# Startup and tail rework of a fused attention, gMLP and MLP block: finer first loads, warm-up matmuls, a new reciprocal square root, and a reordered final layer norm

A Trainium2 kernel in Tile, reviewed for correctness before it was run.

## The reference

~~~python
import math
import jax, jax.numpy as jnp
from jax import lax
import numpy as np
D_MODEL = 2048
BATCH = 1
SEQ = 256
DEPTH = 1
HEAD_DIM = 128
N_HEADS_A = 8
D_A = N_HEADS_A * HEAD_DIM
DILATION_PATTERNS = ((128, 1), (512, 4), (2048, 16))
N_BUCKETS = 32
MAX_DISTANCE = 2048
CHUNK = 128
N_GROUPS_B = 8
D_GROUP_B = 128
D_B = N_GROUPS_B * D_GROUP_B
D_FF = 4 * D_MODEL
D_IN = 3 * D_A + 2 * D_B + 2 * D_MODEL
SPLITS = tuple(np.cumsum([D_A, D_A, D_A, D_B, D_B, D_MODEL]).tolist())
ALPHA = (2 * DEPTH) ** 0.25
BETA = (8 * DEPTH) ** -0.25
LN_EPS = 1e-5
NEG_INF = -1e30
kernel_name = "hybrid_dilated_attn_gmlp_block"
def layer_norm(x, gain, bias):
    xf = x.astype(jnp.float32)
    mean = jnp.mean(xf, axis=-1, keepdims=True)
    var = jnp.mean(jnp.square(xf - mean), axis=-1, keepdims=True)
    y = (xf - mean) * lax.rsqrt(var + LN_EPS) * gain.astype(jnp.float32) + bias.astype(jnp.float32)
    return y.astype(x.dtype)
def t5_causal_bucket(n):
    max_exact = N_BUCKETS // 2
    nf = jnp.maximum(n, 1).astype(jnp.float32)
    large = max_exact + (jnp.log(nf / max_exact) / math.log(MAX_DISTANCE / max_exact)
                         * (N_BUCKETS - max_exact)).astype(jnp.int32)
    large = jnp.minimum(large, N_BUCKETS - 1)
    return jnp.where(n < max_exact, n, large)
def dilated_window_attention(q, k, v, rel_bias, window, dilation):
    B, S, H, Dh = q.shape
    nb = window // dilation
    L = S // dilation
    nblk = -(-L // nb)
    Lp = nblk * nb
    def to_sub(t):
        t = t.reshape(B, L, dilation, H, Dh).transpose(0, 2, 1, 3, 4)
        t = jnp.pad(t, ((0, 0), (0, 0), (0, Lp - L), (0, 0), (0, 0)))
        return t.reshape(B, dilation, nblk, nb, H, Dh)
    def with_prev(t):
        prev = jnp.concatenate([jnp.zeros_like(t[:, :, :1]), t[:, :, :-1]], axis=2)
        return jnp.concatenate([prev, t], axis=3)
    qs = to_sub(q)
    kw = with_prev(to_sub(k))
    vw = with_prev(to_sub(v))
    scores = jnp.einsum('brnqhd,brnkhd->brnhqk', qs, kw).astype(jnp.float32) * (HEAD_DIM ** -0.5)
    qi = jnp.arange(nb)[:, None]
    kj = jnp.arange(2 * nb)[None, :]
    steps = nb + qi - kj
    band = (steps >= 0) & (steps <= nb)
    blk = jnp.arange(nblk)[:, None, None]
    key_ok = (blk * nb + kj[None] - nb) >= 0
    mask = band[None] & key_ok
    bucket = t5_causal_bucket(jnp.clip(steps, 0, nb) * dilation)
    bias = jnp.transpose(rel_bias[bucket].astype(jnp.float32), (2, 0, 1))
    scores = jnp.where(mask[None, None, :, None], scores + bias[None, None, None], NEG_INF)
    m = jnp.max(scores, axis=-1, keepdims=True)
    p = jnp.exp(scores - m)
    den = jnp.sum(p, axis=-1, keepdims=True)
    out = jnp.einsum('brnhqk,brnkhd->brnqhd', p, vw.astype(jnp.float32))
    den_t = jnp.transpose(den[..., 0], (0, 1, 2, 4, 3))
    out = out / den_t[..., None]
    lse = jnp.transpose(m[..., 0], (0, 1, 2, 4, 3)) + jnp.log(den_t)
    def from_sub(t):
        rest = t.shape[5:]
        t = t.reshape((B, dilation, Lp, H) + rest)[:, :, :L]
        t = jnp.moveaxis(t, 1, 2)
        return t.reshape((B, S, H) + rest)
    return from_sub(out), from_sub(lse)
def token_mixers(x, w_in, rel_bias, ln_v_gain, ln_v_bias, w_spatial, b_spatial,
                 w_proj_a, w_proj_b, w_out):
    B, S, _ = x.shape
    proj = jnp.einsum('bsd,de->bse', x, w_in)
    q, k, v, u, vb, ga, gb = jnp.split(proj, SPLITS, axis=-1)
    q = q.reshape(B, S, N_HEADS_A, HEAD_DIM)
    k = k.reshape(B, S, N_HEADS_A, HEAD_DIM)
    v = v.reshape(B, S, N_HEADS_A, HEAD_DIM)
    outs, lses = [], []
    for window, dilation in DILATION_PATTERNS:
        o, l = dilated_window_attention(q, k, v, rel_bias, window, dilation)
        outs.append(o)
        lses.append(l)
    mix_w = jax.nn.softmax(jnp.stack(lses, axis=0), axis=0)
    attn = jnp.sum(mix_w[..., None] * jnp.stack(outs, axis=0), axis=0)
    attn = attn.astype(x.dtype).reshape(B, S, D_A)
    u = jax.nn.gelu(u)
    vb = layer_norm(jax.nn.gelu(vb), ln_v_gain, ln_v_bias)
    nc = S // CHUNK
    vr = vb.reshape(B, nc, CHUNK, N_GROUPS_B, D_GROUP_B)
    causal = jnp.tril(jnp.ones((CHUNK, CHUNK), dtype=bool))
    ws = jnp.where(causal[None], w_spatial, 0.0).astype(vr.dtype)
    z = jnp.einsum('gij,bcjgd->bcigd', ws, vr) + jnp.transpose(b_spatial)[None, None, :, :, None]
    gmlp = (u.reshape(B, nc, CHUNK, N_GROUPS_B, D_GROUP_B) * z).reshape(B, S, D_B)
    y_a = jnp.einsum('bse,ed->bsd', attn, w_proj_a)
    y_b = jnp.einsum('bse,ed->bsd', gmlp, w_proj_b)
    merged = jax.nn.sigmoid(ga) * y_a + jax.nn.sigmoid(gb) * y_b
    return jnp.einsum('bsd,de->bse', merged, w_out)
def squared_relu_mlp(h, w_ff1, b_ff1, w_ff2, b_ff2):
    a = jnp.square(jax.nn.relu(jnp.einsum('bsd,df->bsf', h, w_ff1) + b_ff1))
    return jnp.einsum('bsf,fd->bsd', a, w_ff2) + b_ff2
def setup_inputs(seed: int = 0) -> dict:
    key = jax.random.key(seed)
    ks = jax.random.split(key, 20)
    nrm = jax.random.normal
    f32 = jnp.float32
    x = nrm(ks[0], (BATCH, SEQ, D_MODEL), f32)
    col_scale = jnp.concatenate([
        jnp.ones((2 * D_A,), f32),
        BETA * jnp.ones((D_A,), f32),
        jnp.ones((2 * D_B + 2 * D_MODEL,), f32)]) * (D_MODEL ** -0.5)
    w_in = nrm(ks[1], (DEPTH, D_MODEL, D_IN), f32) * col_scale
    rel_bias = 0.1 * nrm(ks[2], (N_BUCKETS, N_HEADS_A), f32)
    ln_v_gain = 1.0 + 0.01 * nrm(ks[3], (DEPTH, D_B), f32)
    ln_v_bias = 0.01 * nrm(ks[4], (DEPTH, D_B), f32)
    w_spatial = nrm(ks[5], (DEPTH, N_GROUPS_B, CHUNK, CHUNK), f32) * (CHUNK ** -0.5)
    b_spatial = 1.0 + 0.01 * nrm(ks[6], (DEPTH, N_GROUPS_B, CHUNK), f32)
    w_proj_a = nrm(ks[7], (DEPTH, D_A, D_MODEL), f32) * (D_A ** -0.5) * BETA
    w_proj_b = nrm(ks[8], (DEPTH, D_B, D_MODEL), f32) * (D_B ** -0.5) * BETA
    w_out = nrm(ks[9], (DEPTH, D_MODEL, D_MODEL), f32) * (D_MODEL ** -0.5) * BETA
    ln1_gain = 1.0 + 0.01 * nrm(ks[10], (DEPTH, D_MODEL), f32)
    ln1_bias = 0.01 * nrm(ks[11], (DEPTH, D_MODEL), f32)
    w_ff1 = nrm(ks[12], (DEPTH, D_MODEL, D_FF), f32) * (D_MODEL ** -0.5) * BETA
    b_ff1 = 0.01 * nrm(ks[13], (DEPTH, D_FF), f32)
    w_ff2 = nrm(ks[14], (DEPTH, D_FF, D_MODEL), f32) * (D_FF ** -0.5) * BETA
    b_ff2 = 0.01 * nrm(ks[15], (DEPTH, D_MODEL), f32)
    ln2_gain = 1.0 + 0.01 * nrm(ks[16], (DEPTH, D_MODEL), f32)
    ln2_bias = 0.01 * nrm(ks[17], (DEPTH, D_MODEL), f32)
    return {"x": x, "w_in": w_in, "rel_bias": rel_bias, "ln_v_gain": ln_v_gain,
            "ln_v_bias": ln_v_bias, "w_spatial": w_spatial, "b_spatial": b_spatial,
            "w_proj_a": w_proj_a, "w_proj_b": w_proj_b, "w_out": w_out,
            "ln1_gain": ln1_gain, "ln1_bias": ln1_bias, "w_ff1": w_ff1, "b_ff1": b_ff1,
            "w_ff2": w_ff2, "b_ff2": b_ff2, "ln2_gain": ln2_gain, "ln2_bias": ln2_bias}
def reference(x, w_in, rel_bias, ln_v_gain, ln_v_bias, w_spatial, b_spatial,
              w_proj_a, w_proj_b, w_out, ln1_gain, ln1_bias, w_ff1, b_ff1,
              w_ff2, b_ff2, ln2_gain, ln2_bias):
    h = x
    for layer in range(DEPTH):
        mix = token_mixers(h, w_in[layer], rel_bias, ln_v_gain[layer], ln_v_bias[layer],
                           w_spatial[layer], b_spatial[layer], w_proj_a[layer],
                           w_proj_b[layer], w_out[layer])
        h = layer_norm(ALPHA * h + mix, ln1_gain[layer], ln1_bias[layer])
        ff = squared_relu_mlp(h, w_ff1[layer], b_ff1[layer], w_ff2[layer], b_ff2[layer])
        h = layer_norm(ALPHA * h + ff, ln2_gain[layer], ln2_bias[layer])
    return h
_first_inputs = setup_inputs
def setup_inputs(seed=0):
    import zlib
    import numpy as np
    out = dict(_first_inputs(seed))
    spreads = {}
    factors = {'rel_bias': 200.0,
     'ln_v_gain': 200.0,
     'ln_v_bias': 200.0,
     'b_spatial': 200.0,
     'ln1_gain': 148.31,
     'ln1_bias': 149.97,
     'b_ff1': 88.874,
     'b_ff2': 200.0,
     'ln2_gain': 195.594,
     'ln2_bias': 190.496,
     'w_proj_a': 6.112}
    for name, (base, spread) in spreads.items():
        noise = np.random.default_rng([zlib.crc32(name.encode()), seed]).standard_normal(out[name].shape)
        drawn = base * np.exp(spread * noise) if base else spread * noise
        out[name] = __import__('jax').numpy.asarray(drawn.astype(out[name].dtype))
    for name, factor in factors.items():
        out[name] = (out[name] * factor).astype(out[name].dtype)
    return out
_narrow_inputs = setup_inputs
def setup_inputs(seed=0):
    out = dict(_narrow_inputs(seed))
    wider = {'ln_v_gain': 10.56,
     'ln_v_bias': 10.43,
     'b_spatial': 6.78,
     'ln1_gain': 5.58,
     'ln1_bias': 5.58,
     'b_ff1': 5.54,
     'b_ff2': 12.0,
     'ln2_gain': 6.53,
     'ln2_bias': 6.53}
    for name, times in wider.items():
        mean = out[name].mean()
        out[name] = (mean + times * (out[name] - mean)).astype(out[name].dtype)
    return out
_drawn_inputs = setup_inputs
def setup_inputs(seed=0):
    import zlib
    import numpy as np
    out = dict(_drawn_inputs(seed))
    spreads = {}
    factors = {'b_ff2': 8.0}
    for name, (base, spread) in spreads.items():
        noise = np.random.default_rng([zlib.crc32(name.encode()), seed]).standard_normal(out[name].shape)
        drawn = base * np.exp(spread * noise) if base else spread * noise
        out[name] = __import__('jax').numpy.asarray(drawn.astype(out[name].dtype))
    for name, factor in factors.items():
        out[name] = (out[name] * factor).astype(out[name].dtype)
    return out
~~~

## The kernel before

This version passed the check below.

~~~python
import math
from contextlib import ExitStack
import numpy as np
import concourse.bass as bass
import concourse.tile as tile
from concourse import mybir
from concourse.masks import make_identity
from concourse._compat import with_exitstack
F32 = mybir.dt.float32
F32R = mybir.dt.float32r
I32 = mybir.dt.int32
AF = mybir.ActivationFunctionType
ALU = mybir.AluOpType
AX = mybir.AxisListType
P = 128
S = 256
NT = S // P
D = 2048
H = 8
DH = 128
DA = H * DH
G = 8
DB = G * 128
FF = 4 * D
CW = 512
KC = 4
KH = 2
NRAW = 3
RING = tuple(f"R{i}" for i in range(6))
LOOK = len(RING) - 1
NCT = CW // P
NBUCKET = 32
MAXDIST = 2048
ALPHA = 2.0 ** 0.25
EPS = 1e-5
NEG = -1e30
SCALE = DH ** -0.5
PATTERNS = ((128, 1), (512, 4), (2048, 16))
MAGIC = 0x5F3759DF
def shape_constants():
    m = np.arange(384)
    n = 255 - m
    nf = np.maximum(n, 1).astype(np.float32)
    ex = NBUCKET // 2
    large = ex + (np.log(nf / np.float32(ex)) / np.float32(math.log(MAXDIST / ex))
                  * np.float32(NBUCKET - ex)).astype(np.int32)
    bucket = np.where(n < ex, np.maximum(n, 0), np.minimum(large, NBUCKET - 1))
    def count(k):
        return sum(((k >= 0) & (k % d == 0) & (k <= w)).astype(np.float32) for w, d in PATTERNS)
    oh = np.zeros((P, 384), np.float32)
    oh[bucket, m] = 1.0
    oh[NBUCKET] = np.where(count(n) > 0, 0.0, NEG)
    mult = count(128 + np.arange(P)[:, None] - np.arange(256)[None, :])
    return oh, mult.astype(np.float32)
@with_exitstack
def block_kernel(ctx: ExitStack, tc: tile.TileContext, xT, x, w_in, rel_bias, lnv_g, lnv_b, wsT, b_sp,
                 w_pa, w_pb, w_out, ln1_g, ln1_b, ln1_gT, ln1_bT, w_ff1, b_ff1, w_ff2, b_ff2, ln2_g, ln2_b,
                 c_oh, c_mult, out):
    nc = tc.nc
    big = ctx.enter_context(tc.tile_pool(name="big", bufs=1))
    raws = ctx.enter_context(tc.tile_pool(name="raws", bufs=NRAW))
    work = ctx.enter_context(tc.tile_pool(name="work", bufs=2))
    small = ctx.enter_context(tc.tile_pool(name="small", bufs=2))
    dram = ctx.enter_context(tc.tile_pool(name="dram", bufs=1, space=bass.MemoryType.DRAM))
    ps = ctx.enter_context(tc.tile_pool(name="ps", bufs=6, space=bass.MemoryType.PSUM))
    psx = ctx.enter_context(tc.tile_pool(name="psx", bufs=2, space=bass.MemoryType.PSUM))
    ctx.enter_context(tc.manual_schedule())
    def f32(ap):
        return ap.bitcast(F32)
    def bcast(src, n, off=0):
        return bass.AP(tensor=src.tensor, offset=src.offset + off, ap=[[0, P], [1, n]])
    def hilo(hi, lo, src):
        nc.scalar.activation(hi, src, AF.Copy)
        nc.vector.tensor_tensor(lo, src, f32(hi), op=ALU.subtract)
    chunks, pieces, steps = [], [], []
    raw_t, load_with, split_with, load_post = {}, {}, {}, {}
    free = []
    state = dict(split=0)
    class Group:
        def __init__(self, src, col, nk, act, mode, evac, row=0, tags=(), sub=None, after=None):
            self.src, self.col, self.nk, self.act, self.mode, self.evac = src, col, nk, act, mode, evac
            self.row, self.tags, self.sub, self.after = row, tags, sub or nc.vector, after
            self.p = {}
    def add_pieces(g, sizes=None, cs=None):
        out = []
        for c in cs or range(g.nk // KC):
            r0 = g.row + c * KC * P
            chunks.append(g.src[r0:r0 + KC * P, g.col:g.col + CW].rearrange("(k p) n -> p k n", p=P))
            k0 = 0
            for n in (sizes or {}).get(c, (KH,) * (KC // KH)):
                out.append(len(pieces))
                pieces.append(dict(g=g, chunk=len(chunks) - 1, k0=k0, k=c * KC + k0, n=n, last=k0 + n == KC, uses=0))
                k0 += n
        return out
    def add_step(piece, part, first=False, last=False):
        pieces[piece]["uses"] += 1
        steps.append((piece, part, first, last))
        return len(steps) - 1
    def add_group(g, sizes=None):
        hs = add_pieces(g, sizes)
        for h in hs:
            add_step(h, "all", h == hs[0], h == hs[-1])
    def issue_load(j):
        if j >= len(chunks):
            return
        raw_t[j] = raws.tile([P, KC, CW], F32, name="raw")
        parts = [(h["k0"], h["n"]) for h in pieces if h["chunk"] == j] if j == 0 else [(0, KC)]
        for k0, n in parts:
            nc.sync.dma_start(raw_t[j][:, k0:k0 + n, :], chunks[j][:, k0:k0 + n, :])
            if j in load_with:
                load_with[j](k0, n)
    def emit_splits():
        while state["split"] < len(pieces):
            h = pieces[state["split"]]
            tags = h["g"].tags
            tag = next((t for t in free if t in tags), None) or next((t for t in free if t in RING), None)
            if tag is None:
                return
            free.remove(tag)
            if h["chunk"] in split_with:
                split_with[h["chunk"]](h["k0"], h["n"])
            n = h["n"]
            t = big.tile([P, 2, KH, CW], F32R, name="w2", tag=tag)
            h["tag"], h["hi"], h["lo"] = tag, t[:, 0, :n, :], t[:, 1, :n, :]
            sl = raw_t[h["chunk"]][:, h["k0"]:h["k0"] + n, :]
            if h["g"].sub is nc.gpsimd:
                nc.vector.tensor_copy(h["hi"], sl)
            else:
                nc.scalar.activation(h["hi"], sl, AF.Copy)
            h["g"].sub.tensor_tensor(h["lo"], sl, f32(h["hi"]), op=ALU.subtract)
            state["split"] += 1
            if h["last"]:
                issue_load(h["chunk"] + NRAW)
                for f in load_post.pop(h["chunk"], []):
                    f()
    def bank(g, i):
        if i not in g.p:
            g.p[i] = ps.tile([P, CW], F32, name="mm")
        return g.p[i]
    def run_step(s):
        piece, part, first, last = steps[s]
        h = pieces[piece]
        g, n, k0 = h["g"], h["n"], h["k"]
        hi, lo = h["hi"], h["lo"]
        if g.mode == "as":
            toks = range(NT) if part == "all" else [part]
            for i in toks:
                t, cs = (i[0], slice(i[1] * S, (i[1] + 1) * S)) if isinstance(i, tuple) else (i, slice(0, CW))
                p = bank(g, i)[:, cs]
                for kk in range(n):
                    av = g.act(k0 + kk)
                    ah, al = av[:, t * P:(t + 1) * P], av[:, S + t * P:S + (t + 1) * P]
                    nc.tensor.matmul(p, ah, hi[:, kk, cs], start=first and kk == 0, stop=False)
                    nc.tensor.matmul(p, ah, lo[:, kk, cs], start=False, stop=False)
                    nc.tensor.matmul(p, al, hi[:, kk, cs], start=False, stop=last and kk == n - 1)
        else:
            toks = {"lo01": (0, 1), "lo23": (2, 3)}.get(part, range(NCT))
            for ot in toks:
                p = bank(g, ot)
                ws_ = slice(ot * P, (ot + 1) * P)
                for kk in range(n):
                    av = g.act(k0 + kk)
                    st, en = first and kk == 0, last and kk == n - 1
                    if part == "all":
                        nc.tensor.matmul(p, hi[:, kk, ws_], av, start=st, stop=False)
                    if part in ("all", "lo01", "lo23"):
                        nc.tensor.matmul(p[:, :S], lo[:, kk, ws_], av[:, :S], start=False, stop=en)
                    if part in (0, 1):
                        ts = slice(part * P, (part + 1) * P)
                        nc.tensor.matmul(p.rearrange("p (a t) -> p a t", a=2)[:, :, ts], hi[:, kk, ws_],
                                         av.rearrange("p (a t) -> p a t", a=2)[:, :, ts], start=st, stop=False)
        h["uses"] -= 1
        if h["uses"] == 0:
            free.append(h["tag"])
        if last:
            for i in toks:
                g.evac(i, g.p.pop(i))
            if g.after and not g.p:
                g.after()
    later, rounds = [], []
    def halves(p, bias=None):
        t = work.tile([P, S], F32, name="half", tag="half", bufs=3)
        if bias is None:
            nc.scalar.activation(t, p[:, S:], AF.Copy)
        else:
            nc.scalar.activation(t, p[:, S:], AF.Identity, bias=bias)
        s = work.tile([P, S], F32, name="sum", tag="sum", bufs=7)
        nc.vector.tensor_tensor(s, p[:, :S], t, op=ALU.add)
        return s
    def quads(name, tags):
        return [big.tile([P, 4, 2 * S], F32R, name=f"{name}{i}", tag=t) for i, t in enumerate(tags)]
    xs = quads("xs", [f"S1{i}" for i in range(4)])
    qT = big.tile([P, H, S], F32, name="qT", tag="A0")
    kT = big.tile([P, H, S], F32, name="kT", tag="A1")
    vN = big.tile([P, NT, DA], F32, name="vN", tag="A2")
    Bt = big.tile([P, H, S], F32, name="Bt", tag="A3")
    attnT = quads("attnT", ["A4", "A5"])
    vb = big.tile([P, NT, DB], F32, name="vb", tag="S5")
    lnv = big.tile([P, 2, DB], F32, name="lnv", tag="S6")
    wb = big.tile([P, 2, G, P], F32, name="wb", tag="W")
    ws, bsp = wb[:, 0], wb[:, 1]
    mult = big.tile([P, S], F32, name="mult")
    ident = big.tile([P, P], F32, name="ident")
    bff1 = big.tile([P, FF // P], F32, name="bff1")
    gb1 = big.tile([P, 2, D // P], F32, name="gb1")
    tiles = {}
    def bias_rows():
        rb = work.tile([P, P], F32, name="rb", tag="pt")
        oh = work.tile([P, 384], F32, name="oh", tag="e")
        nc.gpsimd.memset(rb, 0.0)
        nc.gpsimd.memset(rb[NBUCKET:NBUCKET + 1, :H], 1.0)
        nc.sync.dma_start(rb[:NBUCKET, :H], rel_bias)
        nc.sync.dma_start(oh, c_oh)
        tiles["rb"], tiles["oh"] = rb, oh
    def bias_toeplitz():
        pr = psx.tile([P, CW], F32, name="aux")
        nc.tensor.matmul(pr[:, :384], tiles["rb"], tiles["oh"], start=True, stop=True)
        rows = work.tile([H, 384], F32, name="rows", tag="s")
        nc.scalar.activation(rows, pr[:H, :384], AF.Copy)
        scr = dram.tile([H, P, 384], F32, name="scr")
        nc.gpsimd.dma_start(scr, rows[:, None, :].to_broadcast([H, P, 384]))
        base = scr[:, :, :]
        nc.gpsimd.dma_start(Bt, bass.AP(tensor=base.tensor, offset=base.offset + P - 1,
                                        ap=[[383, P], [P * 384, H], [1, S]]))
    att = {}
    def attn_scores(h):
        p = psx.tile([P, CW], F32, name="aux")
        nc.tensor.matmul(p[:, :P], qT[:, h, :P], kT[:, h, :P], start=True, stop=True)
        nc.tensor.matmul(p[:, P:P + S], qT[:, h, P:], kT[:, h, :], start=True, stop=True)
        s = work.tile([P, P + S], F32, name="s", tag="s")
        ng = small.tile([P, NT], F32, name="ng")
        den = small.tile([P, NT], F32, name="den")
        for t, (sl, bt) in enumerate(((slice(0, P), Bt[:, h, P:]), (slice(P, P + S), Bt[:, h, :]))):
            nc.vector.scalar_tensor_tensor(s[:, sl], p[:, sl], SCALE, bt, op0=ALU.mult, op1=ALU.add)
            nc.vector.tensor_reduce(ng[:, t:t + 1], s[:, sl], axis=AX.X, op=ALU.max, negate=True)
        e = work.tile([P, P + S], F32, name="e", tag="e")
        for t, (sl, mu) in enumerate(((slice(0, P), mult[:, P:]), (slice(P, P + S), mult))):
            nc.scalar.activation(e[:, sl], s[:, sl], AF.Exp, bias=ng[:, t:t + 1])
            nc.vector.scalar_tensor_tensor(s[:, sl], e[:, sl], 1.0, mu, op0=ALU.mult, op1=ALU.mult,
                                           accum_out=den[:, t:t + 1])
        rec = small.tile([P, NT], F32, name="rec")
        nc.vector.reciprocal(rec, den)
        for t, sl in enumerate((slice(0, P), slice(P, P + S))):
            nc.vector.tensor_scalar(e[:, sl], s[:, sl], rec[:, t:t + 1], None, op0=ALU.mult)
        att[h] = e
    def attn_transpose(h):
        e = att[h]
        p = psx.tile([P, CW], F32, name="aux")
        for c in range(3):
            nc.tensor.transpose(p[:, c * P:(c + 1) * P], e[:, c * P:(c + 1) * P], ident)
        pt = work.tile([P, P + S], F32, name="pt", tag="pt")
        nc.scalar.activation(pt, p[:, :P + S], AF.Copy)
        att[h] = pt
    def attn_values(h):
        pt = att.pop(h)
        p = psx.tile([P, CW], F32, name="aux")
        nc.tensor.matmul(p[:, :S], vN[:, 0, h * DH:(h + 1) * DH], pt[:, :S], start=True, stop=False)
        nc.tensor.matmul(p[:, P:S], vN[:, 1, h * DH:(h + 1) * DH], pt[:, S:], start=False, stop=True)
        d = attnT[h // 4][:, h % 4, :]
        hilo(d[:, :S], d[:, S:], p[:, :S])
    def rsqrt(var, n):
        v = small.tile([P, n], F32, name="rv")
        hv = small.tile([P, n], F32, name="rh")
        y = small.tile([P, n], F32, name="ry")
        t = small.tile([P, n], F32, name="rt")
        nc.vector.tensor_scalar(v, var, EPS, None, op0=ALU.add)
        nc.vector.tensor_scalar(y.bitcast(I32), v.bitcast(I32), 1, None, op0=ALU.arith_shift_right)
        nc.vector.tensor_scalar(hv, v, -0.5, None, op0=ALU.mult)
        nc.vector.tensor_scalar(y.bitcast(I32), y.bitcast(I32), -1.0, float(MAGIC), op0=ALU.mult, op1=ALU.add)
        for _ in range(3):
            if n == 1:
                nc.vector.scalar_tensor_tensor(t, y, hv, y, op0=ALU.mult, op1=ALU.mult)
            else:
                nc.vector.tensor_tensor(t, y, y, op=ALU.mult)
                nc.vector.tensor_tensor(t, t, hv, op=ALU.mult)
            nc.vector.scalar_tensor_tensor(y, t, 1.5, y, op0=ALU.add, op1=ALU.mult)
        return y
    def ln_stats(t):
        mv = small.tile([P, 2], F32, name="mv", bufs=4)
        nc.vector.bn_aggr(mv, tiles["st"][:, t, :, :].rearrange("p a b -> p (a b)"))
        tiles["mv", t], tiles["r", t] = mv, rsqrt(mv[:, 1:2], 1)
    def ln_v_stats():
        st = tiles["vst"]
        mv = small.tile([P, NT, 2], F32, name="mvv")
        for t in range(NT):
            nc.vector.bn_aggr(mv[:, t, :], st[:, t, :, :].rearrange("p a b -> p (a b)"))
        tiles["vmv"], tiles["vr"] = mv, rsqrt(mv[:, :, 1], NT)
    def ln_v(t, c):
        mv, r = tiles["vmv"], tiles["vr"]
        sl = slice(c * CW, (c + 1) * CW)
        nc.vector.scalar_tensor_tensor(vb[:, t, sl], vb[:, t, sl], mv[:, t, 0:1], lnv[:, 0, sl],
                                       op0=ALU.subtract, op1=ALU.mult)
        nc.vector.scalar_tensor_tensor(vb[:, t, sl], vb[:, t, sl], r[:, t:t + 1], lnv[:, 1, sl],
                                       op0=ALU.mult, op1=ALU.add)
    def gmlp(g):
        uT = tiles["uT"]
        if g == 0:
            tiles["gmlpT"] = quads("gmlpT", ["S40", "S41"])
        p = psx.tile([P, CW], F32, name="aux")
        for c in range(NT):
            nc.tensor.matmul(p[:, c * P:(c + 1) * P], vb[:, c, g * P:(g + 1) * P], ws[:, g, :],
                             start=True, stop=True)
        z = work.tile([P, NT, P], F32, name="z", tag="half", bufs=3)
        nc.vector.tensor_tensor(z, p[:, :S].rearrange("p (c i) -> p c i", c=NT),
                                bsp[:, g:g + 1, :].to_broadcast([P, NT, P]), op=ALU.add)
        zz = work.tile([P, S], F32, name="zz", tag="sum", bufs=7)
        nc.vector.tensor_tensor(zz, z.rearrange("p c i -> p (c i)"), uT[:, g, :], op=ALU.mult)
        d = tiles["gmlpT"][g // 4][:, g % 4, :]
        rounds.append((hilo, d[:, :S], d[:, S:], zz))
    def ev_qk(dst, base):
        def ev(ot, p):
            t = work.tile([P, S], F32, name="half", tag="half", bufs=3)
            nc.scalar.activation(t, p[:, S:], AF.Copy)
            nc.vector.tensor_tensor(dst[:, base + ot, :], p[:, :S], t, op=ALU.add)
        return ev
    def ev_v(base):
        def ev(ot, p):
            nc.scalar.activation(vN[:, ot, base:base + CW], p, AF.Copy)
        return ev
    def ev_vb(c):
        def ev(ot, p):
            if c == 0 and ot == 0:
                tiles["vst"] = small.tile([P, NT, 2, 6], F32, name="vst", bufs=1)
            d = vb[:, ot, c * CW:(c + 1) * CW]
            nc.scalar.activation(d, p, AF.Gelu_apprx_tanh)
            nc.vector.bn_stats(tiles["vst"][:, ot, c, :], d)
        return ev
    def ev_u(base):
        def fin(ot, s):
            if base + ot == 0:
                tiles["uT"] = big.tile([P, G, S], F32, name="uT", tag="S6")
            nc.scalar.activation(tiles["uT"][:, base + ot, :], s, AF.Gelu_apprx_tanh)
        def ev(ot, p):
            later.append((fin, ot, halves(p)))
        return ev
    def ev_gate(w, g):
        def fin(ot, s):
            if w == 0 and ot == 0:
                tiles["G", g] = big.tile([P, 2, NCT, S], F32, name="gate", tag=f"A{g}")
            nc.scalar.activation(tiles["G", g][:, w, ot, :], s, AF.Sigmoid)
        def ev(ot, p):
            later.append((fin, ot, halves(p)))
        return ev
    def ev_ya(g):
        def fin(ot, s):
            gt = tiles["G", g]
            nc.vector.tensor_tensor(gt[:, 0, ot, :], gt[:, 0, ot, :], s, op=ALU.mult)
        def ev(ot, p):
            later.append((fin, ot, halves(p)))
        return ev
    def ev_yb(g):
        def fin(ot, s):
            if g == 0 and ot == 0:
                tiles["merged"] = quads("merged", [f"S1{i}" for i in range(4)])
            gt, d = tiles["G", g], tiles["merged"][g][:, ot, :]
            nc.vector.tensor_tensor(s, s, gt[:, 1, ot, :], op=ALU.mult)
            nc.vector.tensor_tensor(s, s, gt[:, 0, ot, :], op=ALU.add)
            rounds.append((hilo, d[:, :S], d[:, S:], s))
        def ev(ot, p):
            later.append((fin, ot, halves(p)))
        return ev
    def start_residual():
        for t in range(NT):
            tiles["y", t] = big.tile([P, D], F32, name="y", tag=f"S4{t}")
            nc.gpsimd.dma_start(tiles["y", t], x[t * P:(t + 1) * P, :])
        tiles["st"] = small.tile([P, NT, 4, 6], F32, name="st")
    def ev_out(c):
        def ev(t, p):
            y = tiles["y", t][:, c * CW:(c + 1) * CW]
            nc.vector.scalar_tensor_tensor(y, y, ALPHA, p, op0=ALU.mult, op1=ALU.add)
            nc.vector.bn_stats(tiles["st"][:, t, c, :], y)
            if c == 3:
                ln_stats(t)
                normalise(t, 0)
        return ev
    def normalise(t, c):
        z = tiles["y", t][:, c * CW:(c + 1) * CW]
        if c == 0:
            nc.vector.tensor_scalar(z, z, tiles["mv", t][:, 0:1], tiles["r", t], op0=ALU.subtract, op1=ALU.mult)
            neg = tiles["neg", t] = small.tile([P, 1], F32, name="neg")
            nc.vector.scalar_tensor_tensor(neg, tiles["mv", t][:, 0:1], -1.0, tiles["r", t], op0=ALU.mult, op1=ALU.mult)
        else:
            nc.scalar.activation(z, z, AF.Identity, bias=tiles["neg", t], scale=tiles["r", t])
    def ln1_part(t, c):
        if t == 0 and c == 0:
            tiles["hT"] = quads("hT", ["S5", "A4", "A5", "W"])
        p = psx.tile([P, CW], F32, name="aux")
        for kk in range(4):
            k = c * 4 + kk
            nc.tensor.transpose(p[:, kk * P:(kk + 1) * P], tiles["y", t][:, k * P:(k + 1) * P], ident)
        if c < 3:
            normalise(t, c + 1)
        for e in range(2):
            hf = work.tile([P, 2, P], F32, name="hf", tag="se"[e])
            for kk in range(2):
                k = c * 4 + 2 * e + kk
                src, gn, bn = p[:, (2 * e + kk) * P:(2 * e + kk + 1) * P], gb1[:, 0, k:k + 1], gb1[:, 1, k:k + 1]
                if e:
                    nc.vector.tensor_scalar(hf[:, kk, :], src, gn, bn, op0=ALU.mult, op1=ALU.add)
                else:
                    nc.scalar.activation(hf[:, kk, :], src, AF.Identity, bias=bn, scale=gn)
            d = tiles["hT"][c][:, 2 * e:2 * e + 2, :]
            hi, lo = d[:, :, t * P:(t + 1) * P], d[:, :, S + t * P:S + (t + 1) * P]
            if e:
                nc.vector.tensor_copy(hi, hf)
            else:
                nc.scalar.activation(hi, hf, AF.Copy)
            nc.vector.tensor_tensor(lo, hf, f32(hi), op=ALU.subtract)
    def load_wide(key, src, tag):
        tiles[key] = big.tile([P, D], F32, name="wide", tag=tag)
        nc.gpsimd.dma_start(tiles[key], bcast(src, D))
    def residual2(c, part):
        sl = slice(c * CW, (c + 1) * CW)
        bb = tiles["b_ff2"][:, sl]
        if part == 0:
            nc.vector.scalar_tensor_tensor(bb, tiles["ln1_b"][:, sl], ALPHA, bb, op0=ALU.mult, op1=ALU.add)
        else:
            y = tiles["y", part - 1][:, sl]
            nc.vector.scalar_tensor_tensor(y, y, ALPHA, tiles["ln1_g"][:, sl], op0=ALU.mult, op1=ALU.mult)
            nc.vector.tensor_tensor(y, y, bb, op=ALU.add)
    def ev_ff1(f):
        def fin(ot, s):
            if ot == 0:
                tiles["a", f] = big.tile([P, NCT, 2 * S], F32R, name="a", tag=f"A{f % 4}")
            a = tiles["a", f]
            q = work.tile([P, S], F32, name="sq", tag="sum", bufs=7)
            nc.vector.scalar_tensor_tensor(q, s, 0.0, s, op0=ALU.max, op1=ALU.mult)
            rounds.append((hilo, a[:, ot, :S], a[:, ot, S:], q))
        def ev(ot, p):
            k = f * NCT + ot
            later.append((fin, ot, halves(p, bff1[:, k:k + 1])))
        return ev
    NB = FF // 1024
    def ev_ff2(blk, c):
        def ev(i, p):
            t, half = i if isinstance(i, tuple) else (i, None)
            y = tiles["y", t][:, c * CW:(c + 1) * CW]
            if blk == NB - 1 and c == 0:
                tiles["st2", t] = small.tile([P, 8, 6], F32, name="st2")
            if half is None:
                nc.vector.tensor_tensor(y, y, p, op=ALU.add)
            else:
                ys = y[:, half * S:(half + 1) * S]
                nc.vector.tensor_tensor(ys, ys, p[:, half * S:(half + 1) * S], op=ALU.add)
            if blk == NB - 1:
                for e in range(2) if half is None else (half,):
                    nc.vector.bn_stats(tiles["st2", t][:, 2 * c + e, :], y[:, e * S:(e + 1) * S])
                if c == 3 and half in (None, 1):
                    ln2(t)
        return ev
    def ln2(t):
        gn, bn, y = tiles["ln2_g"], tiles["ln2_b"], tiles["y", t]
        cs = [slice(c * CW, (c + 1) * CW) for c in range(4)]
        mv = small.tile([P, 2], F32, name="mv", bufs=4)
        nc.vector.bn_aggr(mv, tiles["st2", t].rearrange("p a b -> p (a b)"))
        neg = small.tile([P, 1], F32, name="neg")
        nc.vector.tensor_scalar(neg, mv[:, 0:1], -1.0, None, op0=ALU.mult)
        for c in (3, 2):
            nc.scalar.activation(y[:, cs[c]], y[:, cs[c]], AF.Identity, bias=neg)
            nc.gpsimd.tensor_tensor(y[:, cs[c]], y[:, cs[c]], gn[:, cs[c]], op=ALU.mult)
        r = rsqrt(mv[:, 1:2], 1)
        nc.scalar.activation(y[:, cs[3]], y[:, cs[3]], AF.Copy, scale=r)
        nc.gpsimd.tensor_tensor(y[:, cs[3]], y[:, cs[3]], bn[:, cs[3]], op=ALU.add)
        rows = out[t * P:(t + 1) * P, :]
        nc.scalar.dma_start(rows[:, cs[3]], y[:, cs[3]])
        for c, parts in ((0, 1), (2, 1), (1, 2)):
            if c < 2:
                nc.vector.scalar_tensor_tensor(y[:, cs[c]], y[:, cs[c]], mv[:, 0:1], gn[:, cs[c]],
                                               op0=ALU.subtract, op1=ALU.mult)
            w = CW // parts
            for k in range(parts):
                sl = slice(c * CW + k * w, c * CW + (k + 1) * w)
                nc.vector.scalar_tensor_tensor(y[:, sl], y[:, sl], r, bn[:, sl], op0=ALU.mult, op1=ALU.add)
                nc.sync.dma_start(rows[:, sl], y[:, sl])
    def quad(key):
        return lambda k: tiles[key][k // 4][:, k % 4, :]
    tiles["xs"], tiles["attnT"] = xs, attnT
    actx = quad("xs")
    side = {}
    def at(s, f, *a):
        side.setdefault(s, []).append((f, a))
    o_q, o_k, o_v = 0, DA, 2 * DA
    o_u, o_vb, o_ga, o_gb = 3 * DA, 3 * DA + DB, 3 * DA + 2 * DB, 3 * DA + 2 * DB + D
    gs = [Group(w_in, o_v + i * CW, 16, actx, "as", ev_v(i * CW)) for i in range(2)]
    for c in range(4):
        for g in gs:
            hs = add_pieces(g, {0: (1,) * KC} if g is gs[0] else None, (c,))
            for h in hs:
                add_step(h, "all", c == 0 and h == hs[0], c == 3 and h == hs[-1])
    for i in range(2):
        add_group(Group(w_in, o_q + i * CW, 16, actx, "ws", ev_qk(qT, i * NCT)))
    for i in range(2):
        add_group(Group(w_in, o_k + i * CW, 16, actx, "ws", ev_qk(kT, i * NCT)))
    at(len(steps) - 10, bias_toeplitz)
    s_att = len(steps)
    for h in range(H):
        at(s_att + 1 + 2 * h, attn_scores, h)
        at(s_att + 4 + 2 * h, attn_transpose, h)
        at(s_att + 6 + 2 * h, attn_values, h)
    for i in range(2):
        add_group(Group(w_in, o_vb + i * CW, 16, actx, "as", ev_vb(i)))
    at(len(steps), ln_v_stats)
    for i in range(4):
        at(len(steps) + 1 + i, ln_v, i % 2, i // 2)
    for i in range(2):
        add_group(Group(w_in, o_u + i * CW, 16, actx, "ws", ev_u(i * NCT)))
    for g in range(G):
        at(len(steps) + 3 + 2 * g, gmlp, g)
    for i in range(4):
        add_group(Group(w_in, o_ga + i * CW, 16, actx, "ws", ev_gate(0, i)))
    for i in range(4):
        add_group(Group(w_in, o_gb + i * CW, 16, actx, "ws", ev_gate(1, i)))
    for i in range(4):
        add_group(Group(w_pa, i * CW, 8, quad("attnT"), "ws", ev_ya(i)))
        add_group(Group(w_pb, i * CW, 8, quad("gmlpT"), "ws", ev_yb(i), after=start_residual if i == 3 else None))
    for i in range(3):
        add_group(Group(w_out, i * CW, 16, quad("merged"), "as", ev_out(i)))
    spare = ("A0", "A1", "A2", "A3", "S6")
    wide = tuple(f"S1{i}" for i in range(4))
    at(len(steps), free.extend, spare)
    g = Group(w_out, 3 * CW, 16, quad("merged"), "as", ev_out(3), tags=spare)
    hs = add_pieces(g)
    for t in range(NT):
        for h in hs:
            s = add_step(h, t, h == hs[0], h == hs[-1])
        for c in range(4):
            at((s + 4 + c + (c == 3) if t == 0 else s + 5 + c), ln1_part, t, c)
    at(s + 9, free.extend, wide)
    g = Group(w_ff1, 0, 16, quad("hT"), "ws", ev_ff1(0), tags=spare, sub=nc.gpsimd)
    hs = add_pieces(g)
    for part in (0, 1, "lo01", "lo23"):
        for h in hs:
            s = add_step(h, part, part == 0 and h == hs[0], part not in (0, 1) and h == hs[-1])
    at(s + 1, load_wide, "ln2_b", ln2_b, "S6")
    def ff1(f):
        add_group(Group(w_ff1, f * CW, 16, quad("hT"), "ws", ev_ff1(f), tags=wide if f == 1 else ()))
    def ff2(blk, c):
        return Group(w_ff2, c * CW, 8, lambda k: tiles["a", 2 * blk + k // NCT][:, k % NCT, :], "as",
                     ev_ff2(blk, c), row=blk * 1024, tags=("A4", "A5", "W") if blk == NB - 1 else ())
    ff1(1)
    for key, src, tag in (("b_ff2", b_ff2, "S10"), ("ln1_b", ln1_b, "S11"), ("ln1_g", ln1_g, "S12"),
                          ("ln2_g", ln2_g, "S13")):
        at(len(steps) - 1, load_wide, key, src, tag)
    for i in range(4):
        for j in range(3):
            at(len(steps) + 4 + 3 * i + j, residual2, i, j)
    for b in range(1, NB):
        ff1(2 * b)
        ff1(2 * b + 1)
        if b == NB - 1:
            at(len(steps), free.extend, ("A4", "A5", "W"))
        for c in range(4):
            add_group(ff2(b - 1, c))
    for c in range(2):
        add_group(ff2(NB - 1, c))
    gs = [ff2(NB - 1, c) for c in range(2, 4)]
    hss = [add_pieces(g) for g in gs]
    for part, hs in ((0, hss[0]), (0, hss[1]), (1, hss[0]), ((1, 0), hss[1]), ((1, 1), hss[1])):
        for h in hs:
            add_step(h, part, h == hs[0], h == hs[-1])
    xr = xT.rearrange("(k p) s -> p k s", p=P)
    xraw = [big.tile([P, 8, S], F32, name="xraw", tag=f"S4{i}") for i in range(2)]
    def load_x(c):
        def f(k0, n):
            k = (c % 2) * 4 + k0
            nc.sync.dma_start(xraw[c // 2][:, k:k + n, :], xr[:, c * 4 + k0:c * 4 + k0 + n, :])
        return f
    def split_x(c):
        def f(k0, n):
            if c == 0:
                ks = [(k0, n)]
            else:
                ks = [(0, KC)] if k0 == 0 else []
            for k, m in ks:
                src = xraw[c // 2][:, (c % 2) * 4 + k:(c % 2) * 4 + k + m, :]
                hi, lo = xs[c][:, k:k + m, :S], xs[c][:, k:k + m, S:]
                nc.vector.tensor_copy(hi, src)
                nc.vector.tensor_tensor(lo, src, f32(hi), op=ALU.subtract)
        return f
    load_with.update({2 * c: load_x(c) for c in range(4)})
    split_with.update({2 * c: split_x(c) for c in range(4)})
    free.extend(RING)
    for j in range(NRAW):
        issue_load(j)
    make_identity(nc, ident)
    wide_loads = [(lnv[:, i, :], bcast(s, DB)) for i, s in enumerate((lnv_g, lnv_b))]
    wide_loads += [(ws, wsT), (bsp.rearrange("p g i -> p (g i)"), bcast(b_sp, DB)), (bff1, b_ff1),
                   (gb1[:, 0, :], ln1_gT), (gb1[:, 1, :], ln1_bT), (mult, c_mult)]
    for i, (d, s) in enumerate(wide_loads):
        load_post[7 + i] = [lambda d=d, s=s: nc.sync.dma_start(d, s)]
    load_post[6] = [bias_rows]
    def mask_spatial():
        nc.gpsimd.affine_select(ws, ws, pattern=[[0, G], [1, P]], compare_op=ALU.is_ge, fill=0.0,
                                base=0, channel_multiplier=-1)
    at(s_att, mask_spatial)
    for s in range(len(steps)):
        for f, a in side.get(s, []):
            if f == free.extend:
                f(*a)
        emit_splits()
        for _ in range(len(rounds)):
            f, *a = rounds.pop(0)
            f(*a)
        for _ in range(1 + (len(later) > 4) if later else 0):
            f, *a = later.pop(0)
            f(*a)
        run_step(s)
        for f, a in side.get(s, []):
            if f != free.extend:
                f(*a)
_OUTS = [((S, D), 'float32')]
def kernel(**inputs):
    import concourse.bacc as _bacc
    from concourse.bass_utils import run_bass_kernel_spmd as _run
    a = {k: np.asarray(v) for k, v in inputs.items()}
    oh, mult = shape_constants()
    c = np.ascontiguousarray
    feeds = [
        ("xT", c(a["x"][0].T)), ("x", c(a["x"][0])), ("w_in", c(a["w_in"][0])), ("rel_bias", c(a["rel_bias"])),
        ("lnv_g", c(a["ln_v_gain"][0])), ("lnv_b", c(a["ln_v_bias"][0])),
        ("wsT", c(a["w_spatial"][0].transpose(2, 0, 1))), ("b_sp", c(a["b_spatial"][0].reshape(-1))),
        ("w_pa", c(a["w_proj_a"][0])), ("w_pb", c(a["w_proj_b"][0])), ("w_out", c(a["w_out"][0])),
        ("ln1_g", c(a["ln1_gain"][0])), ("ln1_b", c(a["ln1_bias"][0])),
        ("ln1_gT", c(a["ln1_gain"][0].reshape(D // P, P).T)), ("ln1_bT", c(a["ln1_bias"][0].reshape(D // P, P).T)),
        ("w_ff1", c(a["w_ff1"][0])), ("b_ff1", c(a["b_ff1"][0].reshape(FF // P, P).T)),
        ("w_ff2", c(a["w_ff2"][0])), ("b_ff2", c(a["b_ff2"][0])),
        ("ln2_g", c(a["ln2_gain"][0])), ("ln2_b", c(a["ln2_bias"][0])),
        ("c_oh", oh), ("c_mult", mult),
    ]
    nc = _bacc.Bacc("TRN2", target_bir_lowering=False, num_devices=1, dynamic_dma_scratch_size=8192)
    arrays, args = {}, []
    for name, v in feeds:
        arrays[f"in_{name}_dram"] = v
        args.append(nc.dram_tensor(f"in_{name}_dram", v.shape, mybir.dt.from_np(v.dtype), kind="ExternalInput").ap())
    args.append(nc.dram_tensor("out_0_dram", (S, D), F32, kind="ExternalOutput").ap())
    with tile.TileContext(nc) as tc:
        block_kernel(tc, *args)
    r = _run(nc, [arrays], core_ids=[0])
    return r.results[0]["out_0_dram"].reshape(1, S, D)
~~~

## The change

The change shortens the start and the end of the kernel. The first four weight chunks arrive in smaller DMAs, the first x pieces come through the ACT queue, six identity matmuls wake the PE, and single-row-block steps run every high-part product before the low-part ones. In the last feed-forward block, token tile 0 is finished for all three remaining column groups before token tile 1, so its layer norm overlaps the rest; three extra slots hold the twelve weight pieces this needs. For token tile 1, the reciprocal square root moves to GpSimd, and two column blocks are scaled and shifted on the PE with a diagonal matrix and a bias preloaded in PSUM.

~~~diff
--- before.py
+++ after.py
@@ -28,8 +28,9 @@
 NRAW = 3
 RING = tuple(f"R{i}" for i in range(6))
 LOOK = len(RING) - 1
 NCT = CW // P
+WARM = 6
 NBUCKET = 32
 MAXDIST = 2048
 ALPHA = 2.0 ** 0.25
 EPS = 1e-5
@@ -103,9 +104,9 @@
     def issue_load(j):
         if j >= len(chunks):
             return
         raw_t[j] = raws.tile([P, KC, CW], F32, name="raw")
-        parts = [(h["k0"], h["n"]) for h in pieces if h["chunk"] == j] if j == 0 else [(0, KC)]
+        parts = [(h["k0"], h["n"]) for h in pieces if h["chunk"] == j] if j < 4 else [(0, KC)]
         for k0, n in parts:
             nc.sync.dma_start(raw_t[j][:, k0:k0 + n, :], chunks[j][:, k0:k0 + n, :])
             if j in load_with:
                 load_with[j](k0, n)
@@ -143,9 +144,18 @@
         g, n, k0 = h["g"], h["n"], h["k"]
         hi, lo = h["hi"], h["lo"]
         if g.mode == "as":
             toks = range(NT) if part == "all" else [part]
-            for i in toks:
+            if n == 1:
+                ps_ = [bank(g, i) for i in toks]
+                av = g.act(k0)
+                a = [[av[:, e * S + i * P:e * S + (i + 1) * P] for e in range(2)] for i in toks]
+                for i in toks:
+                    nc.tensor.matmul(ps_[i], a[i][0], hi[:, 0], start=first, stop=False)
+                    nc.tensor.matmul(ps_[i], a[i][1], hi[:, 0], start=False, stop=False)
+                for i in toks:
+                    nc.tensor.matmul(ps_[i], a[i][0], lo[:, 0], start=False, stop=False)
+            for i in toks if n > 1 else ():
                 t, cs = (i[0], slice(i[1] * S, (i[1] + 1) * S)) if isinstance(i, tuple) else (i, slice(0, CW))
                 p = bank(g, i)[:, cs]
                 for kk in range(n):
                     av = g.act(k0 + kk)
@@ -257,24 +267,25 @@
         nc.tensor.matmul(p[:, :S], vN[:, 0, h * DH:(h + 1) * DH], pt[:, :S], start=True, stop=False)
         nc.tensor.matmul(p[:, P:S], vN[:, 1, h * DH:(h + 1) * DH], pt[:, S:], start=False, stop=True)
         d = attnT[h // 4][:, h % 4, :]
         hilo(d[:, :S], d[:, S:], p[:, :S])
-    def rsqrt(var, n):
+    def rsqrt(var, n, eng=None):
+        eng = eng or nc.vector
         v = small.tile([P, n], F32, name="rv")
         hv = small.tile([P, n], F32, name="rh")
         y = small.tile([P, n], F32, name="ry")
         t = small.tile([P, n], F32, name="rt")
-        nc.vector.tensor_scalar(v, var, EPS, None, op0=ALU.add)
-        nc.vector.tensor_scalar(y.bitcast(I32), v.bitcast(I32), 1, None, op0=ALU.arith_shift_right)
-        nc.vector.tensor_scalar(hv, v, -0.5, None, op0=ALU.mult)
-        nc.vector.tensor_scalar(y.bitcast(I32), y.bitcast(I32), -1.0, float(MAGIC), op0=ALU.mult, op1=ALU.add)
+        eng.tensor_scalar(v, var, EPS, None, op0=ALU.add)
+        eng.tensor_scalar(hv, var, EPS, -0.5, op0=ALU.add, op1=ALU.mult)
+        eng.tensor_scalar(y.bitcast(I32), v.bitcast(I32), -0.5, float(MAGIC), op0=ALU.mult, op1=ALU.add)
         for _ in range(3):
             if n == 1:
-                nc.vector.scalar_tensor_tensor(t, y, hv, y, op0=ALU.mult, op1=ALU.mult)
+                eng.tensor_scalar(t, y, hv, y, op0=ALU.mult, op1=ALU.mult)
+                eng.tensor_scalar(y, t, 1.5, y, op0=ALU.add, op1=ALU.mult)
             else:
-                nc.vector.tensor_tensor(t, y, y, op=ALU.mult)
-                nc.vector.tensor_tensor(t, t, hv, op=ALU.mult)
-            nc.vector.scalar_tensor_tensor(y, t, 1.5, y, op0=ALU.add, op1=ALU.mult)
+                eng.tensor_tensor(t, y, y, op=ALU.mult)
+                eng.tensor_tensor(t, t, hv, op=ALU.mult)
+                eng.scalar_tensor_tensor(y, t, 1.5, y, op0=ALU.add, op1=ALU.mult)
         return y
     def ln_stats(t):
         mv = small.tile([P, 2], F32, name="mv", bufs=4)
         nc.vector.bn_aggr(mv, tiles["st"][:, t, :, :].rearrange("p a b -> p (a b)"))
@@ -430,8 +441,9 @@
             k = f * NCT + ot
             later.append((fin, ot, halves(p, bff1[:, k:k + 1])))
         return ev
     NB = FF // 1024
+    LATE = ("A4", "A5", "W", "S10", "S11", "S12")
     def ev_ff2(blk, c):
         def ev(i, p):
             t, half = i if isinstance(i, tuple) else (i, None)
             y = tiles["y", t][:, c * CW:(c + 1) * CW]
@@ -445,34 +457,51 @@
             if blk == NB - 1:
                 for e in range(2) if half is None else (half,):
                     nc.vector.bn_stats(tiles["st2", t][:, 2 * c + e, :], y[:, e * S:(e + 1) * S])
                 if c == 3 and half in (None, 1):
-                    ln2(t)
-        return ev
-    def ln2(t):
-        gn, bn, y = tiles["ln2_g"], tiles["ln2_b"], tiles["y", t]
-        cs = [slice(c * CW, (c + 1) * CW) for c in range(4)]
+                    (ln2_last if t == NT - 1 else ln2_stats)(t)
+        return ev
+    def ln2_stats(t):
         mv = small.tile([P, 2], F32, name="mv", bufs=4)
         nc.vector.bn_aggr(mv, tiles["st2", t].rearrange("p a b -> p (a b)"))
-        neg = small.tile([P, 1], F32, name="neg")
-        nc.vector.tensor_scalar(neg, mv[:, 0:1], -1.0, None, op0=ALU.mult)
+        tiles["mv2", t], tiles["r2", t] = mv, rsqrt(mv[:, 1:2], 1)
+    def ln2_scale(t, c):
+        sl = slice(c * CW, (c + 1) * CW)
+        z = tiles["y", t][:, sl]
+        nc.vector.scalar_tensor_tensor(z, z, tiles["mv2", t][:, 0:1], tiles["ln2_g"][:, sl],
+                                       op0=ALU.subtract, op1=ALU.mult)
+    def ln2_shift(t, c, parts=1):
+        w = CW // parts
+        for k in range(parts):
+            sl = slice(c * CW + k * w, c * CW + (k + 1) * w)
+            z = tiles["y", t][:, sl]
+            nc.vector.scalar_tensor_tensor(z, z, tiles["r2", t], tiles["ln2_b"][:, sl], op0=ALU.mult, op1=ALU.add)
+            nc.sync.dma_start(out[t * P:(t + 1) * P, sl], z)
+    def ln2_block(t, c):
+        ln2_scale(t, c)
+        ln2_shift(t, c)
+    def ln2_last(t):
+        mv = small.tile([P, 2], F32, name="mv", bufs=4)
+        nc.vector.bn_aggr(mv, tiles["st2", t].rearrange("p a b -> p (a b)"))
+        tiles["mv2", t] = mv
+        r = tiles["r2", t] = rsqrt(mv[:, 1:2], 1, nc.gpsimd)
+        pb = {}
         for c in (3, 2):
-            nc.scalar.activation(y[:, cs[c]], y[:, cs[c]], AF.Identity, bias=neg)
-            nc.gpsimd.tensor_tensor(y[:, cs[c]], y[:, cs[c]], gn[:, cs[c]], op=ALU.mult)
-        r = rsqrt(mv[:, 1:2], 1)
-        nc.scalar.activation(y[:, cs[3]], y[:, cs[3]], AF.Copy, scale=r)
-        nc.gpsimd.tensor_tensor(y[:, cs[3]], y[:, cs[3]], bn[:, cs[3]], op=ALU.add)
-        rows = out[t * P:(t + 1) * P, :]
-        nc.scalar.dma_start(rows[:, cs[3]], y[:, cs[3]])
-        for c, parts in ((0, 1), (2, 1), (1, 2)):
-            if c < 2:
-                nc.vector.scalar_tensor_tensor(y[:, cs[c]], y[:, cs[c]], mv[:, 0:1], gn[:, cs[c]],
-                                               op0=ALU.subtract, op1=ALU.mult)
-            w = CW // parts
-            for k in range(parts):
-                sl = slice(c * CW + k * w, c * CW + (k + 1) * w)
-                nc.vector.scalar_tensor_tensor(y[:, sl], y[:, sl], r, bn[:, sl], op0=ALU.mult, op1=ALU.add)
-                nc.sync.dma_start(rows[:, sl], y[:, sl])
+            pb[c] = psx.tile([P, CW], F32, name="aux")
+            nc.tensor.matmul(pb[c], ident, tiles["ln2_b"][:, c * CW:(c + 1) * CW], start=True, stop=False)
+        for c in (3, 2, 0):
+            ln2_scale(t, c)
+        dg = work.tile([P, P], F32, name="dg", tag="half", bufs=3)
+        nc.vector.tensor_scalar(dg, ident, r, None, op0=ALU.mult)
+        for c in (3, 2):
+            sl = slice(c * CW, (c + 1) * CW)
+            z = tiles["y", t][:, sl]
+            nc.tensor.matmul(pb[c], dg, z, start=False, stop=True)
+            nc.scalar.activation(z, pb[c], AF.Copy)
+            nc.scalar.dma_start(out[t * P:(t + 1) * P, sl], z)
+        ln2_shift(t, 0)
+        ln2_scale(t, 1)
+        ln2_shift(t, 1, 2)
     def quad(key):
         return lambda k: tiles[key][k // 4][:, k % 4, :]
     tiles["xs"], tiles["attnT"] = xs, attnT
     actx = quad("xs")
@@ -535,9 +564,9 @@
     def ff1(f):
         add_group(Group(w_ff1, f * CW, 16, quad("hT"), "ws", ev_ff1(f), tags=wide if f == 1 else ()))
     def ff2(blk, c):
         return Group(w_ff2, c * CW, 8, lambda k: tiles["a", 2 * blk + k // NCT][:, k % NCT, :], "as",
-                     ev_ff2(blk, c), row=blk * 1024, tags=("A4", "A5", "W") if blk == NB - 1 else ())
+                     ev_ff2(blk, c), row=blk * 1024, tags=LATE if blk == NB - 1 else ())
     ff1(1)
     for key, src, tag in (("b_ff2", b_ff2, "S10"), ("ln1_b", ln1_b, "S11"), ("ln1_g", ln1_g, "S12"),
                           ("ln2_g", ln2_g, "S13")):
         at(len(steps) - 1, load_wide, key, src, tag)
@@ -547,24 +576,26 @@
     for b in range(1, NB):
         ff1(2 * b)
         ff1(2 * b + 1)
         if b == NB - 1:
-            at(len(steps), free.extend, ("A4", "A5", "W"))
+            at(len(steps), free.extend, LATE[:3])
         for c in range(4):
             add_group(ff2(b - 1, c))
-    for c in range(2):
-        add_group(ff2(NB - 1, c))
-    gs = [ff2(NB - 1, c) for c in range(2, 4)]
-    hss = [add_pieces(g) for g in gs]
-    for part, hs in ((0, hss[0]), (0, hss[1]), (1, hss[0]), ((1, 0), hss[1]), ((1, 1), hss[1])):
+    add_group(ff2(NB - 1, 0))
+    hss = [add_pieces(ff2(NB - 1, c)) for c in range(1, 4)]
+    for part, hs in ((0, hss[0]), (0, hss[1]), (0, hss[2]), (1, hss[0]), (1, hss[1]), ((1, 0), hss[2]), ((1, 1), hss[2])):
         for h in hs:
-            add_step(h, part, h == hs[0], h == hs[-1])
+            s = add_step(h, part, h == hs[0], h == hs[-1])
+        if part == 0 and hs is hss[2]:
+            for c in range(4):
+                at(s + 1 + 2 * c, ln2_block, 0, c)
     xr = xT.rearrange("(k p) s -> p k s", p=P)
     xraw = [big.tile([P, 8, S], F32, name="xraw", tag=f"S4{i}") for i in range(2)]
     def load_x(c):
         def f(k0, n):
             k = (c % 2) * 4 + k0
-            nc.sync.dma_start(xraw[c // 2][:, k:k + n, :], xr[:, c * 4 + k0:c * 4 + k0 + n, :])
+            eng = nc.scalar if c == 0 else nc.sync
+            eng.dma_start(xraw[c // 2][:, k:k + n, :], xr[:, c * 4 + k0:c * 4 + k0 + n, :])
         return f
     def split_x(c):
         def f(k0, n):
             if c == 0:
@@ -582,8 +613,11 @@
     free.extend(RING)
     for j in range(NRAW):
         issue_load(j)
     make_identity(nc, ident)
+    warm = psx.tile([P, CW], F32, name="aux")
+    for _ in range(WARM):
+        nc.tensor.matmul(warm[:, :P], ident, ident, start=True, stop=True)
     wide_loads = [(lnv[:, i, :], bcast(s, DB)) for i, s in enumerate((lnv_g, lnv_b))]
     wide_loads += [(ws, wsT), (bsp.rearrange("p g i -> p (g i)"), bcast(b_sp, DB)), (bff1, b_ff1),
                    (gb1[:, 0, :], ln1_gT), (gb1[:, 1, :], ln1_bT), (mult, c_mult)]
     for i, (d, s) in enumerate(wide_loads):
~~~

## The check

The check is the build for the chip, then a run in the instruction-level simulator with its race detector on. The run must end, and the outputs must be finite and agree with the reference within bounds. The ways it can end:

A. it passes
B. a data race: two accesses to the same memory (SBUF, PSUM or DRAM) that nothing orders, a PSUM bank conflict among them
C. a semaphore race: a wait that different increments can meet, or an increment or clear that is not ordered with a wait and can change what the wait sees
D. deadlock or hang: instructions wait on each other for ever, whether the build finds the cycle, the simulator stops, or the run times out
E. NaN or inf turns up in an output or on the way
F. wrong values: finite, but they differ from the reference by more than the check allows
G. a read of memory that was never written or still holds another tile's data, or an access out of bounds
H. the build refuses the kernel: no space, an operand or instruction that the hardware rules do not allow, or a check of the builder such as low-precision accumulation
I. the chip stops the program with an error

## The review, before the run

**Slots for the last block (largest structural risk).** Part 0 now runs over `hss[0]`, `hss[1]` and `hss[2]` before any second use. Each group has 8 row blocks, so 2 chunks of 2 pieces, and twelve `w2` tiles must be live at the step of `hss[2][3]`.
- The allowed tags are six in `RING` plus six in `LATE`, exactly twelve.
- The four pieces of `ff2(NB - 1, 0)` run as "all" and have returned their tags by then. Eleven are held and the twelfth is available, so `h["hi"]` exists.
- `free.extend` adds only `LATE[:3]`. S10 to S12 are already in `free`: `wide` was added earlier, the pieces of `ff1(1)` returned them, and no group between lists them.
- S10 to S12 hold `b_ff2`, `ln1_b` and `ln1_g` meanwhile. Their last readers are the `residual2` calls, at most 15 steps after `ff1(1)`, far ahead of the last block.
- `ln2_g` (S13) and `ln2_b` (S6) are live to the end, and neither tag is in `LATE`.
- Every slot is 8 KiB per partition for all its users, so SBUF does not grow.

**Deadlock.** Each wait looks backward in program order: splits wait on loads and on earlier matmuls, and loads wait on splits three chunks back. In `ln2_last`, DVE waits on GpSimd for `r`, PE on DVE for `z` and `dg`, and ACT on PE. There is no cycle.

**Small tiles.** `ry` has two buffers and five users: `vr`, r0, r1, r2_0, r2_1. Each third user finds its predecessor's readers finished. `mv` has four buffers and four users. `st2` has two.

**Order of statistics.** `ln2_stats(0)` runs when token 0 of column group 3 is evacuated, after all eight `bn_stats` entries are written. `ln2_block` follows at s+1, 3, 5 and 7, with 16 steps left. For token 1, only `half in (None, 1)` reaches `ln2_last`, after entries 6 and 7.

**PSUM.** `pb[3]` and `pb[2]` fill both `psx` buffers, in different banks. Each opens with `start=True` on the identity times `ln2_b` and closes with `start=False, stop=True`. Earlier `aux` tiles live only inside their own functions, so both slots are free. `warm` is written from a complete `ident` and never read. Banks remain 6 + 2 = 8.

**Diagonal product.** `dg` is `ident` times `r` per partition, so `dg.T @ z` scales row m by r[m]; the preloaded bias adds `ln2_b`. Operands are F32, as in the attention matmuls. ACT overwrites `z` only after reading the matmul that consumed it.

**Single-piece path.** Only chunk 0 of the first V group has n = 1. `last` is never true there, `start=first` applies once per bank, and the three products match the old ones. The old loop is skipped by `toks if n > 1 else ()`.

**Loads.** Chunks 0 to 3 split by piece, and `load_x(1)` gets (0,2) and (2,2), covering rows 4 to 7. `split_x(1)` converts all four rows after both DMAs were issued. Chunk 3 reuses the slot of chunk 0 with both DMAs on the same queue.

**Numerics of rsqrt.** The seed is now `-0.5 * bits + MAGIC` in fp32. Rounding moves it by at most a few hundred bit units out of a 2^23 mantissa, and three Newton steps absorb that. The int32 output stays near 1e9, so it does not overflow. `(y*hv)*y` and `(t+1.5)*y` equal the old formulas.

**Least trusted place.** The GpSimd call `rsqrt(mv[:, 1:2], 1, nc.gpsimd)` needs `tensor_scalar` there with an int32 view, two `[P, 1]` pointer scalars, and an immediate mixed with a pointer. The old code used such forms only on DVE, and never the mixed one. The shift and the three-operand form are gone from this path, leaving only multiply and add. The Trainium skill's VectorE page on scalar operands says that two pointers must share a dtype, which they do here, and that an immediate is fp32 whatever the other scalar's dtype.

Chances: A 0.84, B 0.02, C 0.01, D 0.02, E 0.01, F 0.03, G 0.02, H 0.04, I 0.01.
Forecast: A

## The result

The version passed the check. It also gave the right result on a Trainium2 chip.

## An earlier try

An earlier version of this change was refused by the build:

~~~text
AssertionError: tensor_scalar on nc.gpsimd: op0=arith_shift_right and op1=bypass must each be one of bypass, add, subtract, mult, max, min, is_equal, is_gt, is_ge, is_le, is_lt, the Pool engine's TENSOR_SCALAR op set (neuron-cc: NCC_IXCG966 "Instruction engine check failed (Pool)"; a bit-vector op pair is a Vector-engine-only form there, NCC_IBIR766). not_equal and the bit-vector ops run on nc.vector.tensor_scalar; divide, pow, mod and abs_max on neither engine's tensor_scalar
  line 187, in run_step: g.evac(i, g.p.pop(i))
  line 461, in ev: (ln2_last if t == NT - 1 else ln2_stats)(t)
  line 486, in ln2_last: r = tiles["r2", t] = rsqrt(mv[:, 1:2], 1, nc.gpsimd)
  line 278, in rsqrt: eng.tensor_scalar(y.bitcast(I32), v.bitcast(I32), 1, None, op0=ALU.arith_shift_right)
~~~

From that version to this one:

~~~diff
--- before.py
+++ after.py
@@ -275,16 +275,16 @@
         y = small.tile([P, n], F32, name="ry")
         t = small.tile([P, n], F32, name="rt")
         eng.tensor_scalar(v, var, EPS, None, op0=ALU.add)
-        eng.tensor_scalar(y.bitcast(I32), v.bitcast(I32), 1, None, op0=ALU.arith_shift_right)
-        eng.tensor_scalar(hv, v, -0.5, None, op0=ALU.mult)
-        eng.tensor_scalar(y.bitcast(I32), y.bitcast(I32), -1.0, float(MAGIC), op0=ALU.mult, op1=ALU.add)
+        eng.tensor_scalar(hv, var, EPS, -0.5, op0=ALU.add, op1=ALU.mult)
+        eng.tensor_scalar(y.bitcast(I32), v.bitcast(I32), -0.5, float(MAGIC), op0=ALU.mult, op1=ALU.add)
         for _ in range(3):
             if n == 1:
-                eng.scalar_tensor_tensor(t, y, hv, y, op0=ALU.mult, op1=ALU.mult)
+                eng.tensor_scalar(t, y, hv, y, op0=ALU.mult, op1=ALU.mult)
+                eng.tensor_scalar(y, t, 1.5, y, op0=ALU.add, op1=ALU.mult)
             else:
                 eng.tensor_tensor(t, y, y, op=ALU.mult)
                 eng.tensor_tensor(t, t, hv, op=ALU.mult)
-            eng.scalar_tensor_tensor(y, t, 1.5, y, op0=ALU.add, op1=ALU.mult)
+                eng.scalar_tensor_tensor(y, t, 1.5, y, op0=ALU.add, op1=ALU.mult)
         return y
     def ln_stats(t):
         mv = small.tile([P, 2], F32, name="mv", bufs=4)
@@ -577,7 +577,7 @@
         ff1(2 * b)
         ff1(2 * b + 1)
         if b == NB - 1:
-            at(len(steps), free.extend, LATE)
+            at(len(steps), free.extend, LATE[:3])
         for c in range(4):
             add_group(ff2(b - 1, c))
     add_group(ff2(NB - 1, 0))
~~~

## Which parts matter

Each of these was run through the same check:

- the change without its part at lines 107 to 147 (from `parts = [(h["k0"], h["n"]) for h in pieces if h["chunk"] == j] if j ==`) of the kernel before: passed the check
- the change without its part at lines 566 to 586 (from `nc.sync.dma_start(xraw[c // 2][:, k:k + n, :], xr[:, c * 4 + k0:c * 4 `) of the kernel before: passed the check

## Why

**The engine move.** The riskiest call is `rsqrt(mv[:, 1:2], 1, nc.gpsimd)`. The earlier try was refused here: its helper sent `op0=ALU.arith_shift_right` to GpSimd, and the tool message limits `tensor_scalar` there to bypass, add, subtract, mult, max, min and five comparisons (not_equal is not among them). In this version the n = 1 path has five distinct `tensor_scalar` lines and uses only add and mult. The shift is folded into one multiply-add on the bit view: `eng.tensor_scalar(y.bitcast(I32), v.bitcast(I32), -0.5, float(MAGIC), op0=ALU.mult, op1=ALU.add)`.

The earlier try also used `scalar_tensor_tensor` on GpSimd for n = 1. The build stopped at the shift first, so nothing shows whether that form would have been refused as well.

**The seed.** The bit pattern of an fp32 value of moderate size, such as a variance near 1, is about 1e9 as an integer, where fp32 values lie 64 or 128 apart. Rounding on the read, on `float(MAGIC)` and on the result therefore moves the seed by a few hundred units of 2^23 at most, a relative error of a few 1e-5. The magic-constant seed is already off by a few percent, and three Newton steps remove both. The two replaced lines compute the same formulas: `t` is `(y*hv)*y` and the new `y` is `(t+1.5)*y`. By the arithmetic, `hv` left without its minus would have given finite wrong values, while a wrong sign on the seed's -0.5 would have pushed the bit pattern to about 2.1e9, a float near 1e38, whose first Newton product overflows.

**The slots.** With part 0 running over three column groups before part 1, twelve `w2` tiles are live at the last part-0 step. `RING` has six tags and `LATE` has six others, so the count is exact, provided each tag stands in `free` once. S10 to S12 have been there since the pieces of `ff1(1)` returned them, hence `free.extend, LATE[:3]`.

The earlier try extended by all of `LATE`, which puts S10 to S12 into `free` twice. Two live pieces could then be given one single-buffer tag. The later piece's first write would wait for the earlier piece's part-1 matmuls, and those stand behind the later piece's part-0 matmul in PE order. That would be a deadlock; not run, because the build refused that version before it could appear.

**Reuse of bias tiles.** S10 to S12 last held `b_ff2`, `ln1_b` and `ln1_g`. Their last readers are the `residual2` calls soon after `ff1(1)`, so a `w2` write waits only on instructions that come earlier in the code. `ln2_g` (S13) and `ln2_b` (S6) are not in `LATE`.

**Statistics before use.** Token 0's `ln2_stats` runs at the evacuation of step s. `ln2_block` follows at s+1, s+3, s+5 and s+7, inside the 16 remaining steps, which touch only token 1.

**The PSUM bias.** `pb[3]` and `pb[2]` take both `psx` buffers. Each is opened by the identity matmul with `start=True` and closed by `nc.tensor.matmul(pb[c], dg, z, start=False, stop=True)`, with no other matmul into that bank between. A `start=True` on the second matmul would have dropped the bias. The ACT copy into `z` follows the matmul that reads `z`, because it reads that matmul's output.

**The parts left out.** Without the load and single-piece part (lines 107 to 147) the check passed, and without the part at lines 566 to 586 (the ACT-queue loads and the warm-up) it passed. Neither is needed to pass, and neither repairs another part.

**Not settled.** No run isolates the new layer norm, the slot set or the rsqrt, and the error margin is not shown.

## On a chip

This version also gave the right result on a Trainium2 chip, so for this version and that run little is left open. A simulator pass alone might not show stale reads of the kind the Trainium skill's GPSIMD page describes between consecutive Pool instructions; by the code, the Pool chain in `rsqrt` works on `[P, 1]` tiles, partition by partition, so no core should read another core's output.

## The review in hindsight

The forecast was right. The deciding step was the one under the least trusted place: "The shift and the three-operand form are gone from this path, leaving only multiply and add." The earlier try's refusal shows that the build would not take the shift on GpSimd; whether it would have taken the three-operand form is not shown. The slot count of twelve and the remark that `free.extend` "adds only `LATE[:3]`" closed the other serious risk, although the review did not say what a double listing would do.

One argument is weak. For the finer loads the review wrote "Chunk 3 reuses the slot of chunk 0 with both DMAs on the same queue." The Trainium skill's DMA page says that a shared queue does not order two DMAs. What orders them is that `issue_load(h["chunk"] + NRAW)` comes after the last split of chunk 0, and that the new tile's first write waits for the readers of the old one. The conclusion stands on that instead.

## What to carry to other kernels

When a helper gains an engine argument, check every op in it against what the new engine accepts: here one shift was enough for the build to refuse the kernel. Here an integer shift on a float's bit view became an fp32 multiply, where the result is a seed that later Newton steps refine; this passed the check and came out right on the chip. Elsewhere, check the rounding of the bit pattern and that the result stays in the int32 range. Removing one part of a mixed change and passing again shows that the part is not needed to pass the check, but does not test the parts that stayed in one by one.
